# A change to a kernel

A Trainium2 kernel in raw Bass. Each change is traced through the code before it is run; then its result is given, and at the end why.

## The inputs

From the reference program:

~~~python
D_MODEL = 1024
BATCH = 1
SEQ = 128
DEPTH = 1
DEC_BATCH = 1
DEC_SEQ = 128
PAST_LEN = 128
GRID_W = 64
D_S5 = 768
S5_H = 16
N_S5_GROUPS = D_S5 // S5_H
S5_STATE = 64
D_FNET = D_MODEL - D_S5
N_FNET_GROUPS = 4
FNET_GW = D_FNET // N_FNET_GROUPS
N_EXPERTS = 32
TOP_K = 4
D_FF = D_MODEL
SWIGLU_LIMIT = 7.0
SWIGLU_ALPHA = 1.702
RMS_EPS = 1e-6
DT_MIN = 1e-3
DT_MAX = 1e-1
POS_TEMP = 10000.0
kernel_name = 'hymba_s5_fnet_moe_diffusion_step'
_drawn_inputs = setup_inputs
def setup_inputs(seed: int = 0) -> dict:
    key = jax.random.key(seed)
    ks = jax.random.split(key, 32)
    f32 = jnp.float32
    def nrm(k, shape, scale):
        return scale * jax.random.normal(k, shape, f32)
    G, P, H, E, D = N_S5_GROUPS, S5_STATE, S5_H, N_EXPERTS, D_MODEL
    lam_im = jnp.broadcast_to(jnp.pi * jnp.arange(P, dtype=f32), (DEPTH, 2, G, P)) + nrm(ks[7], (DEPTH, 2, G, P), 0.01)
    return {
        'x_prompt': nrm(ks[0], (BATCH, SEQ, D), 1.0),
        'x_sample': nrm(ks[1], (DEC_BATCH, DEC_SEQ, D), 1.0),
        'c': nrm(ks[2], (DEC_BATCH, D), 1.0),
        'state_s5_re': nrm(ks[3], (DEC_BATCH, DEPTH, 2, G, P), 0.3),
        'state_s5_im': nrm(ks[4], (DEC_BATCH, DEPTH, 2, G, P), 0.3),
        'c_ctx': nrm(ks[5], (D,), 1.0),
        'w_ada': nrm(ks[6], (DEPTH, D, 6 * D), D ** -0.5),
        'b_ada': nrm(ks[8], (DEPTH, 6 * D), 0.01),
        'norm1_g': 1.0 + nrm(ks[9], (DEPTH, D), 0.02),
        'w_in': nrm(ks[10], (DEPTH, D, D), D ** -0.5),
        's5_lam_re': -0.5 + nrm(ks[11], (DEPTH, 2, G, P), 0.01),
        's5_lam_im': lam_im,
        's5_log_dt': jax.random.uniform(ks[12], (DEPTH, 2, G), f32, math.log(DT_MIN), math.log(DT_MAX)),
        's5_b_re': nrm(ks[13], (DEPTH, 2, G, P, H), (2 * H) ** -0.5),
        's5_b_im': nrm(ks[14], (DEPTH, 2, G, P, H), (2 * H) ** -0.5),
        's5_c_re': nrm(ks[15], (DEPTH, 2, G, H, P), (2 * P) ** -0.5),
        's5_c_im': nrm(ks[16], (DEPTH, 2, G, H, P), (2 * P) ** -0.5),
        's5_d': nrm(ks[17], (DEPTH, D_S5), 1.0),
        's5_w_glu': nrm(ks[18], (DEPTH, D_S5, D_S5), D_S5 ** -0.5),
        'w_fnet': nrm(ks[19], (DEPTH, N_FNET_GROUPS, FNET_GW, FNET_GW), FNET_GW ** -0.5),
        'w_out': nrm(ks[20], (DEPTH, D, D), D ** -0.5),
        'norm2_g': 1.0 + nrm(ks[21], (DEPTH, D), 0.02),
        'w_router': nrm(ks[22], (DEPTH, D, E), D ** -0.5),
        'b_router': nrm(ks[23], (DEPTH, E), 0.01),
        'w_gate': nrm(ks[24], (DEPTH, E, D, D_FF), D ** -0.5),
        'b_gate': nrm(ks[25], (DEPTH, E, D_FF), 0.01),
        'w_up': nrm(ks[26], (DEPTH, E, D, D_FF), D ** -0.5),
        'b_up': nrm(ks[27], (DEPTH, E, D_FF), 0.01),
        'w_down': nrm(ks[28], (DEPTH, E, D_FF, D), D_FF ** -0.5),
        'b_down': nrm(ks[29], (DEPTH, E, D), 0.01),
        'norm_f_g': 1.0 + nrm(ks[30], (D,), 0.02),
    }
def setup_inputs(seed=0):
    import zlib
    import numpy as np
    out = dict(_drawn_inputs(seed))
    spreads = {}
    factors = {'s5_lam_re': 3.835,
     'b_router': 3.139,
     'b_gate': 8.0,
     'b_up': 8.0,
     'b_down': 8.0,
     'norm_f_g': 2.764}
    for name, (base, spread) in spreads.items():
        noise = np.random.default_rng([zlib.crc32(name.encode()), seed]).standard_normal(out[name].shape)
        drawn = base * np.exp(spread * noise) if base else spread * noise
        out[name] = __import__('jax').numpy.asarray(drawn.astype(out[name].dtype))
    for name, factor in factors.items():
        out[name] = (out[name] * factor).astype(out[name].dtype)
    return out
~~~

## The kernel

This version passes the check below. Parts that the changes do not touch are left out, as marked.

~~~python
import math
from contextlib import ExitStack
import numpy as np
import concourse.bass as bass
from concourse import mybir
F32 = mybir.dt.float32
BF16 = mybir.dt.bfloat16
I32 = mybir.dt.int32
ALU = mybir.AluOpType
ACT = mybir.ActivationFunctionType
AX = mybir.AxisListType
P = 128
D = 1024
L = 128
KD = D // P
CH = 4
NC = L // CH
G = 48
NP = G // 2
HS = 16
ST = 64
# ... lines 22 to 28 left out
HALF = 512
QU = D // 4
MODW = 256
# ... lines 32 to 37 left out
NSLOT = 12
SCRATCH = 1024
_C = {}
# ... lines 41 to 43 left out
    _C[_n] = (_w, _w + _k)
    _w += _k
CW = _w
def constant_tile(w_fnet):
# ... lines 48 to 60 left out
    tt = CH * (r % NC) + r // NC
# ... lines 62 to 70 left out
    wf = np.zeros((P, 2, P), np.float32)
# ... lines 72 to 92 left out
def laid_out(x):
# ... lines 94 to 102 left out
    rows = np.concatenate([x['b_ada'][0].reshape(6, 4, MODW), x['norm1_g'][0].reshape(1, 4, MODW),
# ... lines 104 to 112 left out
    return [("constants", constant_tile(x['w_fnet'])), ("positions", position_table()),
            ("tokens", token_rows(x['x_prompt'][0], x['x_sample'][0])), ("params", params), ("b", bt), ("c", ct),
            ("rows", rows), ("skip", skip.reshape(2, HS, NP * HS)), ("w_ada", w_ada), ("w_in5", by_partition(x['w_in'][0][:, :DS5], KD)),
            ("w_inf", by_partition(x['w_in'][0][:, DS5:], KD)),
            ("w_glu", by_partition(w_glu, NCT)), ("w_out", by_partition(w_out, KD)),
            ("biases", np.tile(biases, (3, 1))), ("w_router", by_partition(x['w_router'][0], KD)),
# ... lines 119 to 125 stand in the diff
        SLOT = 4 * D * 4
        RING = BASE
        A_OFF = RING + 3 * SLOT
        B_OFF = A_OFF + 25344
        C_OFF = B_OFF + 24576
        W_OFF = C_OFF + 24576
        D_OFF = W_OFF + 18432
        U_OFF = D_OFF + 30720
        X_OFF = RING + 11 * SLOT
        HT_OFF = X_OFF + 8192
        F_OFF = RING + NSLOT * SLOT
        def at(name, off, shape, dt=F32):
            n = int(np.prod(shape[1:])) * (2 if dt == BF16 else 4)
            assert off + n <= 229344, name
            return nc.alloc_sbuf_tensor_at(name, shape, dt, offset=off)
        ring = [at(f"ring{i}", RING + i * SLOT, [P, 4, D]) for i in range(NSLOT)]
# ... lines 142 to 148 stand in the diff
        pos = at("pos", B_OFF + 12288, [P, 2, D])
        h_tok = at("h_tok", B_OFF + 12288, [P, 2, D])
        uc = at("uc", B_OFF + 12288, [64, G, CH, HS])
        KK = at("KK", B_OFF, [P, 5, NP, HS])
        ufT = at("ufT", B_OFF + 7680, [P, 2, 2, L])
# ... lines 154 to 163 left out
        h_mid = at("h_mid", RING + 12288, [P, D])
        bb = at("bb", W_OFF, [P, 2, G, 3, HS])
        wglu = at("wglu", W_OFF, [P, NCT, DS5])
        ca = at("ca", D_OFF, [P, 2, 5, G, HS])
        wout = at("wout", RING + SLOT, [P, NCT, D])
        wout_f = (at("wout_f0", F_OFF + 8192, [P, D]), at("wout_f1", HT_OFF, [P, D]))
# ... lines 170 to 178 stand in the diff
        Fj = at("Fj", F_OFF + 1024, [P, 2, CH, G])
# ... lines 180 to 187 stand in the diff
        bias3 = at("bias3", F_OFF + 8192, [96, 3, D], BF16)
        CO = F_OFF + 8192 + 6144
        cst = at("cst", CO, [P, CW])
        CB = CO + _C["triu"][0] * 4
        otmp = at("otmp", CO + _C["ccbd"][0] * 4, [P, HALF])
# ... lines 193 to 198 left out
        MD = CO + CW * 4
        mod = at("mod", MD, [P, 6 * MODW])
# ... lines 201 to 211 left out
        GA = MD + 6 * MODW * 4
        fso = at("fso", MD + 2048, [G, 2, P])
        gains = at("gains", GA, [P, 2, MODW])
# ... lines 215 to 230 left out
        ss = at("ss", GA + 3584 + 192, [P, 8])
# ... lines 232 to 237 left out
        yo = at("yo", RING + SLOT, [P, 2, D])
        sq_end = at("sq_end", RING + SLOT + 8192, [P, 4, HALF])
        def C(name, rows=slice(None)):
            a, b = _C[name]
            return cst[rows, a:b]
        ps = ctx.enter_context(nc.psum_tensor("ps", [P, 8, HALF], F32))
        mods_dram = nc.dram_tensor("mod_rows_kept", [2, 3, D], F32, kind="Internal").ap()
        S = {}
        def sem(name):
            if name not in S:
                S[name] = ctx.enter_context(nc.semaphore(name))
# ... lines 249 to 257 stand in the diff
        for n_, k_ in STAGES:
            first[n_] = len(bank_of)
            for i_ in range(k_ if isinstance(k_, int) else len(k_)):
                b_ = len(bank_of) % NB if isinstance(k_, int) else k_[i_]
                bank_of.append(b_)
                turn_of.append(uses[b_])
                uses[b_] += 1
        bank_full = sem("bank_full")
        bank_drained = [sem(f"bank_drained{b}") for b in range(8)]
        def bank(stage, i=0):
            return ps[:, bank_of[first[stage] + i], :]
        def claim(pe, stage, i=0):
            n = first[stage] + i
            if turn_of[n]:
                pe.wait_ge(bank_drained[bank_of[n]], turn_of[n])
            return bank(stage, i)
        def filled(eng, stage, i=0):
            eng.wait_ge(bank_full, first[stage] + i + 1)
            return bank(stage, i)
        def drained(ins, stage, i=0):
            ins.then_inc(bank_drained[bank_of[first[stage] + i]], 1)
        def emptied(eng, stage, i=0):
            n = first[stage] + i
            eng.wait_ge(bank_drained[bank_of[n]], turn_of[n] + 1)
        OUT = [[ps[:, dq, tau * QU:(tau + 1) * QU] for dq in range(4)] for tau in range(2)]
        def out_half(h):
# ... lines 284 to 291 stand in the diff
            early_home[u_], early_turn[u_] = h_, seen[h_]
            seen[h_] += 1
        early_in = [sem(f"early_in{i}") for i in range(5)]
# ... lines 295 to 301 stand in the diff
        def mod_bank(j):
# ... lines 303 to 315 stand in the diff
        last_in = [sem(f"last_expert_row{k}_in") for k in range(4)]
        unit_in = [[sem(f"{turn}_expert_{u}_in") for u in UNITS] for turn in ("even", "odd")]
        unit_used = [sem(f"expert_{u}_used") for u in UNITS]
# ... lines 319 to 335 left out
        def _(sp):
            def load(dst, src, s):
                sp.dma_start(dst, src).then_inc(sem(s), 16)
            def early(unit):
                h, turn = early_home[unit], early_turn[unit]
                if turn:
                    sp.wait_ge(early_used[h], turn)
# ... lines 343 to 364 stand in the diff
                load(skip[r0:r0 + 16, :, :].rearrange("p k h -> p (k h)"), skip_d[g2], "skip_in")
            load(wrt[:, :, :].rearrange("p k e -> p (k e)"), w_router, "route_in")
            sp.wait_ge(early_used[SPARE], 1)
            for r in range(2):
                load(ca[:, r, 0, :, :].rearrange("p g h -> p (g h)"), c_d[:, r * G * HS:(r + 1) * G * HS], "c_in")
            early((2, 0))
            sp.wait_ge(bank_full, first["u1b"] + 1)
            for unit in ((2, 1), (3, 0), (3, 1), (4, 0)):
                early(unit)
            sp.wait_ge(bank_full, first["uf"] + 1)
# ... lines 375 to 386 left out
            sp.wait_ge(bank_full, first["yf"] + 1)
# ... lines 388 to 391 left out
            for i in (1, 2):
                sp.wait_ge(early_used[i], seen[i])
# ... lines 394 to 407 left out
            sp.wait_ge(early_used[0], seen[0])
# ... lines 409 to 412 left out
            sp.wait_ge(bank_full, first["y"] + 3)
            prefetch(0, 0)
            sp.wait_ge(sem("bias_ready"), 1)
            sp.wait_ge(bank_full, first["zT"] + 3)
            prefetch(0, 1)
            sp.wait_ge(sem("yc_ready"), 3)
            sp.wait_ge(bank_full, first["fin"] + 1)
            prefetch(0, 2)
            prefetch(1, 0)
            sp.wait_ge(bank_full, first["o3"] + 1)
# ... lines 423 to 426 left out
            sp.wait_ge(bank_full, first["lg1"] + 1)
# ... lines 428 to 459 left out
            load_half(w_down[0, NE - 1], 1, 0)
            sp.wait_ge(unit_used[0], rounds_before(NE - 1))
            load(gfs[:, :], norm_f_g, "gainf_in")
            sp.wait_ge(unit_used[3], done)
            for k in range(4):
                sp.dma_start(ring[HOME[1][2][1]][:, k, :],
# ... lines 466 to 474 stand in the diff
            chunks = b[rows].rearrange("p (c x) -> p c x", x=16)
            return copy(SL[rows, 1:NC + 1, r, at0:at0 + 16], chunks[:, ::-1, :] if d else chunks)
        def uc_out(copy, b, tau, n, jj):
            return copy(uc[:, 24 * n:24 * n + 24, 2 * tau + jj, :],
                        b[64 * jj:64 * jj + 64, 0:384].rearrange("p (g h) -> p g h", h=HS))
        def zt_out(copy, b, kb):
            return copy(zT[:, 2 * kb:2 * kb + 2, :].rearrange("p g (j x) -> p j g x", j=CH),
                        b.rearrange("p (j g x) -> p j g x", j=CH, g=2))
        def one_stream(a, s):
            return a.rearrange("p (a s c) -> p a s c", s=2, c=NC)[:, :, s, :]
        def state_rows(copy, t, d):
            rows = slice(64 * d, 64 * d + 64)
            chunks = slice(NC - 1 - t, NC - 5 - t if t < NC - 4 else None, -1) if d else slice(t, t + 4)
            return copy(SC[rows, :, :, :, :].rearrange("p r g k (s c) -> p (r g k s) c", c=NC)[:, :, chunks],
                        SL[rows, t:t + 4, :, :].rearrange("p t r x -> p (r x) t"))
        @block.gpsimd
        def _(pool):
            pool.memset(pos[:, :, :], 0.0).then_inc(sem("cleared"), 1)
# ... lines 493 to 501 stand in the diff
            for g2 in range(2):
                r0 = 64 * g2 + 32
                pool.tensor_tensor(KK[r0:r0 + 16, 0, :, :], KK[r0:r0 + 16, 0, :, :], skip[r0:r0 + 16, :, :], ALU.add)\
                    .then_inc(sem("skip_added"), 1)
            for jj in range(CH):
# ... lines 507 to 519 left out
            for tau in range(2):
                if tau:
                    pool.wait_ge(sem("h2_ready"), 2)
                    for b_ in range(2):
                        h = slice(b_ * HALF, (b_ + 1) * HALF)
                        pool.wait_ge(sem("x2_ready"), 3 + b_)
                        pool.tensor_tensor(h_mid[:, h], x_tok[:, tau, h], rb[:, 2, h], ALU.mult).then_inc(sem("hg_ready"), 1)
                else:
                    pool.wait_ge(sem("x2_ready"), 2)
                    pool.tensor_tensor(h_mid[:, :], x_tok[:, tau, :], rb[:, 2, :], ALU.mult).then_inc(sem("hg_ready"), 1)
                for b_ in range(2):
                    pool.wait_ge(sem("hr_ready"), 2 if tau == 0 else 3 + b_)
# ... lines 532 to 540 left out
        def _(pe):
            ident = C("ident")
            def tr(out, src):
                k = src.shape[0]
# ... lines 545 to 559 stand in the diff
                if j == 1:
                    pe.wait_ge(early_used[early_home[j, b_]], early_turn[j, b_] + 1)
                    pe.sem_inc(sem("mod_filled"), 1)
                    return
                for q in range(4):
                    ins = pe.matmul(out[32 * q:32 * q + 32, :], ident[:, 32 * q:32 * q + 32], mod[:, j * MODW:(j + 1) * MODW],
                                    start=False, stop=True, skip_group_check=True)
                ins.then_inc(sem("mod_filled"), 1)
            def gt_bank(r, stage, i, at):
# ... lines 569 to 572 left out
                full(ins)
            def turn_rows(b, j):
                for k in range(2):
# ... lines 576 to 588 stand in the diff
            pe.wait_ge(sem("h_ready"), 2)
            for i in range(4):
                b = claim(pe, "hT", i)
# ... lines 592 to 596 left out
            pe.wait_ge(sem("mod_rows"), 1)
            b = claim(pe, "m1T")
            full(turn_rows(b[:, 0:256], 1))
            def project(n, tau, b, ready):
                for k in range(KD):
                    if tau == 0:
                        if n == 0 and k % 4 == 0:
                            pe.wait_ge(sem(f"w5_in{k // 4}"), 16)
                        pe.wait_ge(sem(ready), 2 * k + 2)
                    ins = pe.matmul(b[:, 0:384], hT[:, k, tau * P:(tau + 1) * P], w5[:, k, n * 384:(n + 1) * 384],
# ... lines 607 to 620 stand in the diff
            for i in range(2):
                gt_bank(0, "gt0b", i, 2 + i)
            b = claim(pe, "su")
            pe.wait_ge(sem("shift_turned"), 1)
            for kk in range(2):
                for q in range(4):
                    k = 2 * q + kk
                    ins = pe.matmul(b[32 * q:32 * q + 32, 0:384], shift_cols[:, 2 * k:2 * k + 32], w5[:, k, 0:384],
                                    start=(kk == 0), stop=(kk == 1), skip_group_check=True)
            full(ins)
# ... lines 631 to 636 stand in the diff
            pe.wait_ge(sem("gm_ready"), 2)
# ... lines 638 to 643 stand in the diff
                for n in range(8):
# ... lines 645 to 652 stand in the diff
            for kb in range(3):
                for r in range(2):
                    banks = [claim(pe, "loc", 4 * kb + 2 * r + g2) for g2 in range(2)]
                    for n in range(8):
                        k = 8 * kb + n
                        for g2 in range(2):
                            rows = slice(64 * g2, 64 * g2 + 64)
                            o = banks[g2].rearrange("p (c n s) -> p n s c", n=8, s=2)
                            ins = pe.matmul(o[:, n], GT[rows, r, k, :], U[rows, k, :].rearrange("p (s c) -> p s c", c=NC),
                                            start=True, stop=True)
                            if n == 7:
# ... lines 664 to 669 stand in the diff
                for k in range(KD):
                    ins = pe.matmul(b[:, t * 256:(t + 1) * 256], wfn[:, k, t * P:(t + 1) * P], hT[:, k, :],
                                    start=(k == 0), stop=(k == KD - 1))
            full(ins)
            mod_half(3, 1)
            pe.wait_ge(sem("ca_ready"), 1)
            pe.wait_ge(sem("ufT_ready"), 1)
            pe.wait_ge(sem("m12_ready"), 1)
            m12 = cst[:, _C["ccbd"][0]:_C["ccbd"][0] + 512]
# ... lines 679 to 723 left out
            for kb in range(3):
                b = claim(pe, "y", kb)
                for kk in range(8):
                    k = 8 * kb + kk
                    for g2 in range(2):
                        rows = slice(64 * g2, 64 * g2 + 64)
                        pe.matmul(b[rows, kk * 64:(kk + 1) * 64], U[rows, k, :], T[rows, :, k, :],
                                  start=(kk == 0), stop=False, skip_group_check=True)
            pe.wait_ge(sem("states_laid"), NC // 2)
# ... lines 733 to 774 left out
            pe.wait_ge(sem("state"), NC)
# ... lines 776 to 855 left out
            def scatter(r):
                pe.wait_ge(sem("ys_ready"), r + 2)
                pe.wait_ge(sem("selT_ready"), 2 * r + 4)
                for tau in range(2):
                    for dq in range(4):
                        rows = slice(32 * dq, 32 * dq + 32)
# ... lines 862 to 912 left out
            for bb_ in range(8):
                if uses[bb_]:
                    pe.wait_ge(bank_drained[bb_], uses[bb_])
# ... lines 916 to 934 left out
        def _(act):
            def copy_signal(dst, src, stage, i, s):
                drained(act.copy(dst, src), stage, i)
                emptied(act, stage, i)
                act.sem_inc(sem(s), 1)
            act.wait_ge(sem("params_in"), 16)
            act.activation(sc[:, 1, :], PT[:, 192:240], ACT.Exp).then_inc(sem("dt_ready"), 1)
            act.wait_ge(sem("er_ready"), 1)
            act.activation(sc[:, 4, :], sc[:, 3, :], ACT.Exp).then_inc(sem("mag_ready"), 1)
# ... lines 944 to 962 stand in the diff
                return a.rearrange("p (k g) -> p g k", g=2).unsqueeze(3).broadcast_to([P, 2, NP, 2])
            def a4(x, r):
                return a4c[:, x, r, :].rearrange("p (g k s) -> p g k s", g=2, s=2)
            act.copy(a4(0, 0), per_stream(Ap[:, 0, 4, :])).then_inc(sem("tables_laid"), 1)
# ... lines 967 to 985 stand in the diff
                emptied(act, stage, i)
                act.sem_inc(sem("GT_ready"), 1)
            act.wait_ge(sem("tables_laid"), 6)
            act.wait_ge(sem("cleared"), 6)
            act.wait_ge(sem("gm_ready"), 1)
            fwd, bwd = slice(0, 64), slice(64, 128)
            for x in (0, 2):
                act.copy(bb[fwd, 0, :, x, :], gm[fwd, 0, :, 3, :]).then_inc(sem("bb_laid"), 1)
            for x in (1, 2):
                act.copy(bb[bwd, 0, :, x, :], gm[bwd, 0, :, 0, :]).then_inc(sem("bb_laid"), 1)
            def shift_columns(k):
                for s in range(2):
                    x = one_stream(hT[:, k, :], s)
                    act.activation(x, x, ACT.Identity, bias=shift_cols[:, 2 * k + s:2 * k + s + 1]).then_inc(sem("hT_shifted"), 1)
            act.wait_ge(sem("mod_filled"), 2)
            act.copy(mod[:, 0:MODW], mod_bank(0)).then_inc(sem("shift_row"), 1)
# ... lines 1002 to 1017 left out
            def uc_halves(n, tau, stage, i):
                b = filled(act, stage, i)
                uc_out(act.copy, b, tau, n, 0).then_inc(sem("uc_ready"), 1)
                drained(uc_out(act.copy, b, tau, n, 1), stage, i)
# ... lines 1022 to 1029 left out
            act.copy(bb[fwd, 1, :, 0, :], gm[fwd, 1, :, 3, :]).then_inc(sem("bb_laid"), 1)
            act.copy(bb[bwd, 1, :, 1, :], gm[bwd, 1, :, 0, :]).then_inc(sem("bb_laid"), 1)
            act.mul(bb[fwd, 1, :, 2, :], gm[fwd, 1, :, 3, :], -1.0).then_inc(sem("bb_laid"), 1)
            act.mul(bb[bwd, 1, :, 2, :], gm[bwd, 1, :, 0, :], -1.0).then_inc(sem("bb_laid"), 1)
# ... lines 1034 to 1036 left out
            for i in range(3):
                b = filled(act, "U", i)
                copy_signal(U[:, 8 * i:8 * i + 8, :], b.rearrange("p (k x) -> p k x", x=TC), "U", i, "U_ready")
            for i in range(12):
                loc_out(act.copy, filled(act, "loc", i), i, 0).then_inc(sem("loc_ready_act"), 1)
            def mod_sum(j):
# ... lines 1043 to 1048 stand in the diff
                ins = act.copy(ufT[:, t, :, :].rearrange("p s (j c) -> p s j c", c=NC),
                               b[:, t * 256:(t + 1) * 256].rearrange("p (j s c) -> p s j c", s=2, c=NC))
            drained(ins, "uf")
            emptied(act, "uf")
            act.sem_inc(sem("ufT_ready"), 1)
            def lay_states(t, halves=(0, 1)):
                act.wait_ge(sem("state"), t + 3)
                for d in halves:
                    state_rows(act.copy, t, d).then_inc(sem("states_laid"), 1)
# ... lines 1058 to 1078 left out
            for kb in range(3):
                b = filled(act, "y", kb)
                drained(act.activation(Zg[:, kb, :, :].rearrange("p j (k h) -> p k j h", h=HS),
# ... lines 1082 to 1091 left out
            for kb in range(3):
                b = filled(act, "zT", kb)
                drained(zt_out(act.copy, b, kb), "zT", kb)
                emptied(act, "zT", kb)
                act.sem_inc(sem("zT_ready"), 1)
            act.copy(lgr[:, NE:NE + 2], C("eye", slice(0, 2))[:, 0:2]).then_inc(sem("lgr_ready"), 1)
            act.wait_ge(sem("lgr_full"), 1)
            act.copy(lgr[:, 0:NE], ps[0:2, 5, 0:NE]).then_inc(sem("lgr_ready"), 1)
            for i in range(3):
                if i == 2:
                    act.wait_ge(sem("lgc_full"), 1)
                    act.copy(lgc[:, :], ps[:, 5, 256:256 + NE + 2]).then_inc(sem("lgc_ready"), 1)
                b = filled(act, "glu", i)
                drained(act.activation(ycT[:, 2 * i:2 * i + 2, :], b.rearrange("p (t x) -> p t x", x=256), ACT.Sigmoid),
# ... lines 1106 to 1110 left out
            act.copy(gate2[0][:, :], b[:, 0:QU]).then_inc(sem("gate2_ready"), 1)
            drained(act.copy(gate2[1][:, :], b[:, QU:2 * QU]), "g2")
# ... lines 1113 to 1123 left out
            def norm2(tau):
                act.wait_ge(sem("x2_ready"), 2 * tau + 2)
                act.activation(h2[:, tau, :], x_tok[:, tau, :], ACT.Square, scale=D ** -0.5, accum_out=ss[:, tau:tau + 1])\
                    .then_inc(sem("ss_ready"), 1)
                act.wait_ge(sem("ss_ready"), 3 + tau)
                act.activation(ss[:, 4 + tau:5 + tau], ss[:, tau:tau + 1], ACT.Sqrt, bias=EPS).then_inc(sem("rms_ready"), 1)
            def scale_row(tau):
                act.wait_ge(sem("rs_ready"), tau + 2)
                for b_ in range(2):
                    h = slice(b_ * HALF, (b_ + 1) * HALF)
                    act.wait_ge(sem("hg_ready"), 1 if tau == 0 else 2 + b_)
                    act.mul(h_mid[:, h], h_mid[:, h], ss[:, 6 + tau:7 + tau]).then_inc(sem("hr_ready"), 1)
# ... lines 1136 to 1143 left out
            for dq in range(4):
                act.wait_ge(bank_drained[dq], uses[dq])
# ... lines 1146 to 1149 left out
            def empty_x(r):
                act.wait_ge(sem("gathered"), r + 1)
                act.copy(Xs[:, :], pX).then_inc(sem("Xs_ready"), 1)
            empty_x(0)
            act.wait_ge(sem("X_turned"), 1)
            act.copy(XT[:, :, :], pT.rearrange("p (n x) -> p n x", x=P)).then_inc(sem("XT_ready"), 1)
# ... lines 1156 to 1167 left out
            for tau in range(2):
                for h in range(2):
                    if h or tau:
                        act.wait_ge(sem("xg_ready"), 2 * tau + h)
                    act.activation(sq_end[:, 2 * tau + h, :].rearrange("p (q c) -> p q c", q=2), out_half(h)[:, :, tau, :], ACT.Square,
                                   scale=D ** -0.5, accum_out=rsm[:, tau, h:h + 1]).then_inc(sem("ss_ready"), 1)
# ... lines 1174 to 1182 stand in the diff
            n_ = [0]
            def link(ins):
                n_[0] += 1
                ins.then_inc(sem("dve_chain"), 1)
                dve.wait_ge(sem("dve_chain"), n_[0])
            def tt(o, a, b_, op):
                link(dve.tensor_tensor(o, a, b_, op))
# ... lines 1190 to 1223 left out
            def cmul(ore, oim, ar, ai, br, bi, t):
                tt(ore, ar, br, ALU.mult)
                tt(t, ai, bi, ALU.mult)
                tt(ore, ore, t, ALU.subtract)
                tt(oim, ar, bi, ALU.mult)
                tt(t, ai, br, ALU.mult)
# ... lines 1230 to 1245 stand in the diff
            tt(v(13), v(13), v(10), ALU.mult)
            tt(v(14), A(1, 1), v(0), ALU.mult)
# ... lines 1248 to 1268 stand in the diff
            dve.sem_inc(sem("gm_ready"), 1)
            tt(gm[:, 1], wr, bi, ALU.mult)
            tt(prod[:, :, :, :], wi, br, ALU.mult)
            tt(gm[:, 1], gm[:, 1], prod[:, :, :, :], ALU.add)
            dve.sem_inc(sem("gm_ready"), 1)
            dve.wait_ge(sem("c_in"), 32)
            dve.wait_ge(sem("tables_laid"), 6)
# ... lines 1276 to 1294 left out
            for i in range(12):
                link(loc_out(dve.tensor_copy, filled(dve, "loc", i), i, 1))
                dve.wait_ge(sem("loc_ready_act"), i + 1)
                dve.sem_inc(bank_drained[bank_of[first["loc"] + i]], 1)
            def both(step):
                return SL[:, step, :, :]
            for step in range(NC):
# ... lines 1302 to 1304 left out
                dve.tensor_tensor(both(step + 1), both(step + 1), scan_p[:, :, :], ALU.add).then_inc(sem("state"), 1)
                dve.wait_ge(sem("state"), step + 1)
            state_rows(dve.tensor_copy, NC - 4, 1).then_inc(sem("states_laid"), 1)
# ... lines 1308 to 1323 left out
            def residual(tau, dh, stage, i=0):
# ... lines 1325 to 1327 left out
                dve.sem_inc(bank_drained[bank_of[first[stage] + i]], 1)
                tt(x_tok[:, tau, h], x_tok[:, tau, h], otmp[:, :], ALU.add)
                dve.sem_inc(sem("x2_ready"), 1)
            def scales(tau):
                dve.wait_ge(sem("rms_ready"), 2 + tau)
                link(dve.reciprocal(ss[:, 6 + tau:7 + tau], ss[:, 4 + tau:5 + tau]))
                dve.sem_inc(sem("rs_ready"), 1)
                tt(rsm[:, tau, :], lgc[:, NE:NE + 2], ss[:, 6 + tau:7 + tau].broadcast_to([P, 2]), ALU.mult)
            def logits(tau):
# ... lines 1337 to 1341 left out
                dve.sem_inc(bank_drained[bank_of[first[f"lg{tau}"]]], 1)
# ... lines 1343 to 1359 left out
            dve.sem_inc(bank_drained[bank_of[first["xT2"]]], 1)
# ... lines 1361 to 1378 left out
            dve.sem_inc(bank_drained[bank_of[first["rk"]]], 1)
# ... lines 1380 to 1385 left out
            dve.sem_inc(bank_drained[bank_of[first["cu"]]], 1)
# ... lines 1387 to 1398 left out
            dve.sem_inc(bank_drained[bank_of[first["tb"]]], 1)
# ... lines 1400 to 1421 left out
            with dve.Fori(0, total) as R:
# ... lines 1423 to 1447 left out
                dve.scalar_tensor_tensor(out=g2x[:, :], in0=gate2[1][:, :], scalar=slot_s[:, 1:2], in1=g2x[:, :],
                                         op0=ALU.mult, op1=ALU.add).then_inc(sem("g2x_ready"), 1)
# ... lines 1450 to 1454 left out
            def with_gain(tau, h):
                cols = slice(h * HALF, (h + 1) * HALF)
                dve.tensor_tensor(yo[:, tau, cols].rearrange("p (q c) -> p q c", q=2), out_half(h)[:, :, tau, :],
                                  gfs[:, cols].rearrange("p (q c) -> p q c", q=2), ALU.mult).then_inc(sem("xg_ready"), 1)
            def mean_square(tau):
                dve.wait_ge(sem("ss_ready"), 6 + 2 * tau)
                tt(ss[:, tau:tau + 1], rsm[:, tau, 0:1], rsm[:, tau, 1:2], ALU.add)
                dve.sem_inc(sem("ms_ready"), 1)
            def finish(tau):
                dve.wait_ge(sem("rms_ready"), 4 + tau)
                link(dve.reciprocal(ss[:, 6 + tau:7 + tau], ss[:, 4 + tau:5 + tau]))
                dve.wait_ge(sem("xg_ready"), 2 * tau + 2)
                link(dve.tensor_scalar(yo[:, tau, :], yo[:, tau, :], ss[:, 6 + tau:7 + tau], None, ALU.mult))
                dve.sem_inc(sem("y_ready"), 1)
            with_gain(0, 1)
            dve.wait_ge(sem("ss_ready"), 5)
            with_gain(0, 0)
# ... lines 1472 to 1482 stand in the diff
    nc = bacc.Bacc("TRN2", target_bir_lowering=False, num_devices=1, dynamic_dma_scratch_size=SCRATCH)
    arrays, args = {}, []
    for name, a in laid_out({k: np.asarray(v) for k, v in inputs.items()}):
        a = np.ascontiguousarray(a)
        arrays[f"in_{name}"] = a
        args.append(nc.dram_tensor(f"in_{name}", a.shape, mybir.dt.from_np(a.dtype), kind="ExternalInput").ap())
    for i, shape in enumerate(_OUTS):
# ... lines 1490 to 1493 stand in the diff
~~~

## The check

Each version is built for the chip and then run in the instruction-level simulator with its race detector on. The run must end, and the outputs must be finite and agree with the reference within bounds. A version can fail by a data race, a semaphore race, a deadlock, NaN or inf, wrong values, a read of memory that it has not written, or a refusal by the build. The simulator fills memory that was never written with NaN and refuses most reads of bytes that still belong to an earlier tile. The race detector takes semaphore waits and drains, with what follows from them, as order. Queue order serves between TensorE's matmuls and transposes, except in the row-tile case below; on another engine it does not order a compute instruction's write after an earlier compute instruction's read, whatever the distance. It also counts as data races, when nothing orders them, two engines on one PSUM bank and 32-partition quadrant, reads included; two matmuls from different row tiles of one tiling mode into one bank and quadrant; and two Pool instructions in which different Q7 cores both read or both write the same 16 partitions, the cores being counted from each operand's start partition. A wait on an engine's compute instruction covers its earlier compute instructions. Most reads of SBUF or PSUM bytes last written under another tensor's name are refused, padding included.

## Change 1, to the kernel above

~~~diff
--- before.py
+++ after.py
@@ -119,7 +119,7 @@
             ("b_router", x['b_router']), ("w_gate", x['w_gate']), ("w_up", x['w_up']), ("w_down", down),
             ("norm_f_g", np.tile(x['norm_f_g'], (P, 1)))]
 def build(nc, cst_d, pos_d, x_d, params_d, b_d, c_d, rows_d, skip_d, w_ada, w_in5, w_inf, w_glu, w_out, biases, w_router,
-          b_router, w_gate, w_up, w_down, norm_f_g, y_prompt, y_sample, new_re, new_im):
+          b_router, w_gate, w_up, w_down, norm_f_g, y_rows, new_re, new_im):
     ctx = ExitStack()
     with ctx:
         BASE = 128 + SCRATCH
@@ -142,7 +142,7 @@
         HOME = (((9, 10), (5, 6), (3, 4)), ((7, 8), (1, 2), (11, 0)))
         pairs = {a: at(f"pair{a}", RING + a * SLOT, [P, KD, D]) for a in (1, 3, 5, 7, 9)}
         spare = at("spare", D_OFF, [P, 4, D])
-        spare_w = at("spare_w", W_OFF, [P, 4, D])
+        spare_c = at("spare_c", C_OFF, [P, 4, D])
         gm = at("gm", A_OFF, [P, 2, G, CH, HS])
         SL = at("SL", A_OFF, [P, NC + 1, 2, 2 * G])
         prod = at("prod", B_OFF, [P, G, CH, HS])
@@ -170,9 +170,9 @@
         U = at("U", U_OFF, [P, NP, TC])
         scan_p = at("scan_p", U_OFF + 6144, [P, 2, 2 * G])
         x_tok = at("x_tok", X_OFF, [P, 2, D])
-        sc = at("sc", HT_OFF, [P, 16, G])
-        Ap = at("Ap", HT_OFF + 3072, [P, 2, 5, G])
-        P4 = at("P4", HT_OFF + 4992, [P, 2, CH, G])
+        sc = at("sc", U_OFF, [P, 16, G])
+        Ap = at("Ap", U_OFF + 3072, [P, 2, 5, G])
+        P4 = at("P4", U_OFF + 4992, [P, 2, CH, G])
         hT = at("hT", HT_OFF, [P, KD, 256])
         ycT = at("ycT", HT_OFF, [P, KD, 256])
         PT = at("PT", F_OFF, [P, 256])
@@ -180,8 +180,8 @@
         Aj = at("Aj", F_OFF + 2560, [P, 2, CH, G])
         a4c = at("a4c", F_OFF + 4096, [P, 2, 2, 2 * G])
         scan_w = at("scan_w", F_OFF + 5632, [P, 2, 2, 2 * G])
-        scale_cols = at("scale_cols", F_OFF, [P, 2 * KD])
-        shift_cols = at("shift_cols", F_OFF + 64, [P, 48])
+        scale_cols = at("scale_cols", F_OFF + 7168, [P, 2 * KD])
+        shift_cols = at("shift_cols", F_OFF + 7232, [P, 48])
         shift_u = at("shift_u", U_OFF, [P, 384])
         h2 = at("h2", F_OFF, [P, 2, D])
         Bt = at("Bt", F_OFF + 8192, [P, 2, G, HS])
@@ -249,9 +249,9 @@
             return S[name]
         N_T = 10
         NB = 5
-        STAGES = (("m12", (0,)), ("hT", (1, 2, 3, 4)), ("m1T", (7,)), ("gt0a", (2, 3)), ("m1Tb", (7,)), ("gt0b", (4, 6)), ("su", (5,)),
-                  ("gt0c", (2, 3)), ("u0", (0, 1)), ("u1a", (4,)), ("gt1", (2, 3, 6, 2, 3, 6)), ("u1b", (5,)), ("U", 3),
-                  ("loc", 12), ("uf", 1), ("Z", 2), ("K", 4), ("yf", 1), ("y", (4, 6, 7)),
+        STAGES = (("hT", (1, 2, 3, 4)), ("m1T", (7,)), ("gt0a", (2, 3)), ("m1Tb", (7,)), ("gt0b", (4, 6)), ("su", (5,)),
+                  ("gt0c", (2, 3)), ("u0", (0, 1)), ("u1a", (4,)), ("gt1", (2, 3, 6, 2, 3, 6)), ("u1b", (5,)),
+                  ("U", (0, 1, 2)), ("loc", (3, 4, 0, 1, 2, 3, 4, 0, 1, 2, 3, 4)), ("m12", (0,)), ("uf", (1,)), ("Z", 2), ("K", 4), ("yf", 1), ("y", (4, 6, 7)),
                   ("zT", (4, 6, 7)), ("glu", (4, 6, 7)), ("fin", (5,)), ("g2", (4,)), ("o", (0, 1, 2)), ("xT0", (5, 6)), ("lg0", (4,)), ("xT1", (5,)),
                   ("o3", (3,)), ("xT2", (6,)), ("lg1", (7,)), ("rk", (5,)), ("cu", (7,)), ("tb", (4,)))
         first, bank_of, turn_of, uses = {}, [], [], [0] * 8
@@ -284,8 +284,8 @@
             return ps[:, 2 * h:2 * h + 2, :].rearrange("p q (t c) -> p q t c", t=2)
         pG, pU, pX, pY = (ps[:, b, 0:QU] for b in (4, 5, 6, 7))
         pA, pS, pT = (ps[:, b, QU:2 * QU] for b in (4, 5, 6))
-        SPARE, SPARE_W = 3, 4
-        EARLY = (((1, 0), 2), ((1, 1), SPARE), ((0, 0), SPARE_W), ((0, 1), 2), ((2, 0), 2), ((2, 1), 0), ((3, 0), 2), ((3, 1), 0),
+        SPARE, SPARE_C = 3, 4
+        EARLY = (((1, 0), 2), ((1, 1), SPARE), ((0, 0), SPARE_C), ((0, 1), 2), ((2, 0), 2), ((2, 1), 0), ((3, 0), 2), ((3, 1), 0),
                  ((4, 0), 2), ((4, 1), 1), ((5, 0), 0), ((5, 1), 2))
         early_home, early_turn, seen = {}, {}, [0] * 5
         for u_, h_ in EARLY:
@@ -295,7 +295,7 @@
         early_used = [sem(f"early_used{i}") for i in range(5)]
         def early_tile(unit):
             h = early_home[unit]
-            return spare if h == SPARE else spare_w if h == SPARE_W else ring[h]
+            return spare if h == SPARE else spare_c if h == SPARE_C else ring[h]
         def early_wait(eng, unit):
             eng.wait_ge(early_in[early_home[unit]], 16 * (early_turn[unit] + 1))
             return early_tile(unit)
@@ -303,13 +303,8 @@
             b, col = ((5, 0), (7, 0), (6, 0), (6, 1), (7, 0), (5, 0))[j]
             return ps[:, b, col * MODW:(col + 1) * MODW]
         block = ctx.enter_context(nc.Block())
-        def tok_rows(j, s):
-            b = (j % 2) * 64 + s * 32
-            return slice(b, b + 32), j // 2
-        def store_tokens(eng, j):
-            for s, t in ((0, y_prompt), (1, y_sample)):
-                rows, tau = tok_rows(j, s)
-                eng.dma_start(t[0].rearrange("(c j) d -> j c d", j=CH)[j], yo[rows, tau, :]).then_inc(sem("y_out"), 16)
+        def store_tokens(eng, tau):
+            eng.dma_start(y_rows[tau], yo[:, tau, :]).then_inc(sem("y_out"), 16)
         W3 = (w_gate, w_up, w_down)
         UNITS = ("gate", "up", "down", "down_end")
         LAST = NE // 2 - 1
@@ -343,22 +338,24 @@
                 sp.dma_start(early_tile(unit)[:, :, :].rearrange("p k c -> p (k c)"), w_ada[unit[0], unit[1]])\
                     .then_inc(early_in[h], 16)
             load(PT[:, :], params_d, "params_in")
-            load(cst[:, :], cst_d, "cst_in")
+            load(cst[:, 0:P], cst_d[:, 0:P], "ident_in")
             load(x_tok[:, :, :].rearrange("p t d -> p (t d)"), x_d, "x_in")
             sp.wait_ge(sem("cleared"), 1)
             for j in range(2):
                 load(pos[64 * j + 32:64 * j + 64, :, :].rearrange("p t d -> p (t d)"), pos_d[j], "pos_in")
             early((1, 0))
-            early((1, 1))
-            load(Bt[:, :, :, :].rearrange("p r g h -> p (r g h)"), b_d, "b_in")
             sp.wait_ge(sem("cleared"), 4)
             for s in range(2):
                 load(mod[s:P:32, :], rows_d[:, 0:6 * MODW], "rows_in")
                 load(gains[s:P:32, :, :].rearrange("q n i -> q (n i)"), rows_d[:, 6 * MODW:8 * MODW], "rows_in")
+            early((1, 1))
             for h in range(2):
                 load(w5[:, 4 * h:4 * h + 4, :].rearrange("p k c -> p (k c)"), w_in5[:, 4 * h * DS5:4 * (h + 1) * DS5], f"w5_in{h}")
+                if h == 0:
+                    load(Bt[:, :, :, :].rearrange("p r g h -> p (r g h)"), b_d, "b_in")
             early((0, 0))
             early((0, 1))
+            load(cst[:, P:CW], cst_d[:, P:CW], "cst_in")
             load(wfn[:, :, :].rearrange("p k c -> p (k c)"), w_inf, "wfn_in")
             for g2 in range(2):
                 r0 = 64 * g2 + 32
@@ -466,9 +463,8 @@
                              w_down[0, NE - 1].rearrange("(p b k) c -> b p k c", p=P, b=2)[1][:, k, :])\
                     .then_inc(last_in[k], 16)
             sp.wait_ge(sem("y_ready"), 1)
-            for j in (0, 1):
-                store_tokens(sp, j)
-            sp.wait_ge(sem("y_out"), 16 * 8)
+            store_tokens(sp, 0)
+            sp.wait_ge(sem("y_out"), 16 * 2)
         def loc_out(copy, b, i, d):
             kb, r, g2 = i // 4, i // 2 % 2, i % 2
             at0, rows = g2 * G + 16 * kb, slice(64 * d, 64 * d + 64)
@@ -493,9 +489,7 @@
             pool.memset(cs[:, :], 0.0).then_inc(sem("cleared"), 1)
             pool.memset(mod[:, :], 0.0).then_inc(sem("cleared"), 1)
             pool.memset(gains[:, :, :], 0.0).then_inc(sem("cleared"), 1)
-            pool.wait_ge(sem("mod_rows"), 1)
             pool.memset(shift_cols[:, :], 0.0).then_inc(sem("cleared"), 1)
-            pool.wait_ge(early_used[SPARE_W], 1)
             pool.memset(bb[:, :, :, :, :], 0.0).then_inc(sem("cleared"), 1)
             pool.wait_ge(sem("skip_in"), 32)
             pool.wait_ge(sem("KK_ready"), 4)
@@ -545,15 +539,17 @@
                 return pe.transpose(out, src, ident[0:k, 0:k])
             def full(ins):
                 ins.then_inc(bank_full, 1)
-            def mod_half(j, b_):
+            def mod_half(j, b_, ks=range(4)):
                 out = mod_bank(j)
                 w = early_wait(pe, (j, b_))
-                for k in range(4):
+                for k in ks:
                     kk = 4 * b_ + k
                     for q in range(4):
                         ins = pe.matmul(out[32 * q:32 * q + 32, :], cs[:, 2 * kk:2 * kk + 32],
                                         w[:, k, q * MODW:(q + 1) * MODW], start=(kk == 0), stop=(kk == 7 and j == 1),
                                         skip_group_check=True)
+                if ks[-1] < 3:
+                    return
                 ins.then_inc(early_used[early_home[j, b_]], 1)
                 if b_ == 0:
                     return
@@ -576,13 +572,7 @@
                     c0 = j * MODW + k * P
                     ins = tr(b[:, k * P:(k + 1) * P], mod[:, c0:c0 + P])
                 return ins
-            pe.wait_ge(sem("cst_in"), 16)
-            b = claim(pe, "m12")
-            for t in range(2):
-                wf = C("wfbd")[:, t * P:(t + 1) * P]
-                pe.matmul(b[:, t * 256:t * 256 + P], C("ccbd"), wf, start=True, stop=True)
-                ins = pe.matmul(b[:, t * 256 + P:(t + 1) * 256], C("nscbd"), wf, start=True, stop=True)
-            full(ins)
+            pe.wait_ge(sem("ident_in"), 16)
             pe.wait_ge(sem("cs_ready"), 1)
             mod_half(1, 0)
             mod_half(1, 1)
@@ -607,14 +597,13 @@
                                     start=(k == 0), stop=(n == 1 and k == KD - 1), skip_group_check=True)
                 return ins
             u0 = [claim(pe, "u0", tau) for tau in range(2)]
-            project(0, 0, u0[0], "hT_scaled")
+            for tau in range(2):
+                project(0, tau, u0[tau], "hT_scaled")
             mod_half(0, 0)
-            project(0, 1, u0[1], "hT_scaled")
-            pe.wait_ge(sem("rows_in"), 16 * 4)
-            mod_half(0, 1)
             pe.wait_ge(sem("gm_ready"), 1)
             for i in range(2):
                 gt_bank(0, "gt0a", i, i)
+            mod_half(0, 1)
             pe.wait_ge(sem("shift_row"), 1)
             b = claim(pe, "m1Tb")
             full(turn_rows(b[:, 0:256], 0))
@@ -631,6 +620,7 @@
             for i in range(2):
                 gt_bank(0, "gt0c", i, 4 + i)
             pe.wait_ge(sem("shift_u_ready"), 1)
+            pe.wait_ge(sem("cst_in"), 16)
             for tau in range(2):
                 full(pe.matmul(u0[tau][:, 0:384], C("ssel"), shift_u[:, :], start=False, stop=True, skip_group_check=True))
             full(project(1, 0, claim(pe, "u1a"), "hT_shifted"))
@@ -638,6 +628,8 @@
             for i in range(6):
                 gt_bank(1, "gt1", i, i)
             full(project(1, 1, claim(pe, "u1b"), "hT_shifted"))
+            emptied(pe, "gt1", 5)
+            mod_half(2, 0, range(0, 2))
             pe.wait_ge(sem("uc_ready"), 8)
             for i in range(3):
                 b = claim(pe, "U", i)
@@ -645,8 +637,7 @@
                     k = 8 * i + n
                     ins = tr(b[:, n * 64:(n + 1) * 64], uc[:, 2 * k:2 * k + 2, :, :].rearrange("p g j h -> p (g j h)"))
                 full(ins)
-            emptied(pe, "gt1", 5)
-            mod_half(2, 0)
+            mod_half(2, 0, range(2, 4))
             pe.wait_ge(sem("U_ready"), 3)
             pe.wait_ge(sem("GT_ready"), 12)
             pe.wait_ge(sem("bb_ready"), 1)
@@ -664,6 +655,12 @@
                                 full(ins)
             mod_half(2, 1)
             mod_half(3, 0)
+            b = claim(pe, "m12")
+            for t in range(2):
+                wf = C("wfbd")[:, t * P:(t + 1) * P]
+                pe.matmul(b[:, t * 256:t * 256 + P], C("ccbd"), wf, start=True, stop=True)
+                ins = pe.matmul(b[:, t * 256 + P:(t + 1) * 256], C("nscbd"), wf, start=True, stop=True)
+            full(ins)
             pe.wait_ge(sem("wfn_in"), 16)
             b = claim(pe, "uf")
             for t in range(2):
@@ -944,19 +941,30 @@
             act.activation(sc[:, 15, 0:16], PT[:, 240:256], ACT.Sigmoid).then_inc(sem("sig_ready"), 1)
             act.wait_ge(sem("angle_ready"), 1)
             act.activation(sc[:, 8:10, :], sc[:, 6:8, :], ACT.Sin).then_inc(sem("sin_ready"), 1)
-            act.wait_ge(sem("pos_added"), 1)
             for tau in range(2):
+                act.wait_ge(sem("pos_added"), tau + 1)
                 act.activation(h_tok[:, tau, :], x_tok[:, tau, :], ACT.Square, scale=D ** -0.5, accum_out=ss[:, tau:tau + 1])\
                     .then_inc(sem("ss_ready"), 1)
             act.wait_ge(sem("ss_ready"), 2)
             act.activation(ss[:, 4:6], ss[:, 0:2], ACT.Sqrt, bias=EPS).then_inc(sem("rms_ready"), 1)
+            act.wait_ge(sem("rs_ready"), 1)
+            for tau in range(2):
+                act.mul(h_tok[:, tau, :], x_tok[:, tau, :], ss[:, 6 + tau:7 + tau]).then_inc(sem("h_ready"), 1)
             act.wait_ge(sem("powers"), 1)
             act.copy(P4[0:64, :, :, :], Ap[0:64, :, 3::-1, :]).then_inc(sem("P4_ready"), 1)
             act.copy(P4[64:128, :, :, :], Ap[64:128, :, 0:4, :]).then_inc(sem("P4_ready"), 1)
-            act.wait_ge(sem("rs_ready"), 1)
-            for tau in range(2):
-                act.mul(h_tok[:, tau, :], x_tok[:, tau, :], ss[:, 6 + tau:7 + tau]).then_inc(sem("h_ready"), 1)
-            copy_signal(cst[:, _C["ccbd"][0]:_C["ccbd"][0] + 512], filled(act, "m12"), "m12", 0, "m12_ready")
+            def turned(stage, cols):
+                b = filled(act, stage)[:, 0:256].rearrange("p (k q r) -> p k q r", k=2, q=4)
+                drained(act.copy(cols.rearrange("p (q k s) -> p k q s", k=2, s=2), b[:, :, :, 0:2]), stage)
+                emptied(act, stage)
+            turned("m1T", scale_cols[:, :])
+            for k in range(KD):
+                b = filled(act, "hT", k // 2)[:, (k % 2) * 256:(k % 2 + 1) * 256]
+                for s in range(2):
+                    act.mul(one_stream(hT[:, k, :], s), one_stream(b, s), scale_cols[:, 2 * k + s:2 * k + s + 1]).then_inc(sem("hT_scaled"), 1)
+                if k % 2 == 1:
+                    act.wait_ge(sem("hT_scaled"), 2 * k + 2)
+                    act.sem_inc(bank_drained[bank_of[first["hT"] + k // 2]], 1)
             act.copy(Aj[0:64, :, :, :], Ap[0:64, :, 1:5, :]).then_inc(sem("tables_laid"), 1)
             act.copy(Aj[64:128, :, :, :], Ap[64:128, :, 4:0:-1, :]).then_inc(sem("tables_laid"), 1)
             def per_stream(a):
@@ -967,19 +975,6 @@
             act.copy(a4(0, 1), per_stream(Ap[:, 0, 4, :])).then_inc(sem("tables_laid"), 1)
             act.copy(a4(1, 0), per_stream(Ap[:, 1, 4, :])).then_inc(sem("tables_laid"), 1)
             act.mul(a4(1, 1), per_stream(Ap[:, 1, 4, :]), -1.0).then_inc(sem("tables_laid"), 1)
-            def turned(stage, cols):
-                b = filled(act, stage)[:, 0:256].rearrange("p (k q r) -> p k q r", k=2, q=4)
-                drained(act.copy(cols.rearrange("p (q k s) -> p k q s", k=2, s=2), b[:, :, :, 0:2]), stage)
-                emptied(act, stage)
-            act.wait_ge(sem("tables_laid"), 6)
-            turned("m1T", scale_cols[:, :])
-            for k in range(KD):
-                b = filled(act, "hT", k // 2)[:, (k % 2) * 256:(k % 2 + 1) * 256]
-                for s in range(2):
-                    act.mul(one_stream(hT[:, k, :], s), one_stream(b, s), scale_cols[:, 2 * k + s:2 * k + s + 1]).then_inc(sem("hT_scaled"), 1)
-                if k % 2 == 1:
-                    act.wait_ge(sem("hT_scaled"), 2 * k + 2)
-                    act.sem_inc(bank_drained[bank_of[first["hT"] + k // 2]], 1)
             def gt_out(r, stage, i, at):
                 b = filled(act, stage, i)
                 drained(act.copy(GT[:, r, 4 * at:4 * at + 4, :], b.rearrange("p (k x) -> p k x", x=P)), stage, i)
@@ -1043,6 +1038,7 @@
                 act.wait_ge(sem("mod_filled"), max(j, 3) + 1)
                 act.activation(mod[:, j * MODW:(j + 1) * MODW], mod_bank(j), ACT.Identity, bias=1.0 if j == 4 else 0.0)\
                     .then_inc(sem("mod_sums"), 1)
+            copy_signal(cst[:, _C["ccbd"][0]:_C["ccbd"][0] + 512], filled(act, "m12"), "m12", 0, "m12_ready")
             act.wait_ge(sem("ca_ready"), 1)
             b = filled(act, "uf")
             for t in range(2):
@@ -1174,9 +1170,8 @@
                 act.wait_ge(sem("ms_ready"), tau + 1)
                 act.activation(ss[:, 4 + tau:5 + tau], ss[:, tau:tau + 1], ACT.Sqrt, bias=EPS).then_inc(sem("rms_ready"), 1)
             act.wait_ge(sem("y_ready"), 2)
-            for j in (2, 3):
-                store_tokens(act, j)
-            act.wait_ge(sem("y_out"), 16 * 8)
+            store_tokens(act, 1)
+            act.wait_ge(sem("y_out"), 16 * 2)
             act.wait_ge(sem("state_out"), 64)
         @block.vector
         def _(dve):
@@ -1230,16 +1225,17 @@
                 tt(oim, oim, t, ALU.add)
             dve.wait_ge(sem("x_in"), 16)
             dve.wait_ge(sem("pos_in"), 32)
-            tt(x_tok[:, :, :], x_tok[:, :, :], pos[:, :, :], ALU.add)
-            dve.sem_inc(sem("pos_added"), 1)
+            for tau in range(2):
+                tt(x_tok[:, tau, :], x_tok[:, tau, :], pos[:, tau, :], ALU.add)
+                dve.sem_inc(sem("pos_added"), 1)
             cmul(A(0, 2), A(1, 2), A(0, 1), A(1, 1), A(0, 1), A(1, 1), v(5))
             cmul(A(0, 3), A(1, 3), A(0, 2), A(1, 2), A(0, 1), A(1, 1), v(5))
+            dve.wait_ge(sem("rms_ready"), 1)
+            link(dve.reciprocal(ss[:, 6:8], ss[:, 4:6]))
+            dve.sem_inc(sem("rs_ready"), 1)
             cmul(A(0, 4), A(1, 4), A(0, 2), A(1, 2), A(0, 2), A(1, 2), v(5))
             dve.sem_inc(sem("powers"), 1)
             link(dve.tensor_scalar(v(12), A(0, 1), -1.0, None, ALU.add))
-            dve.wait_ge(sem("rms_ready"), 1)
-            link(dve.reciprocal(ss[:, 6:8], ss[:, 4:6]))
-            dve.sem_inc(sem("rs_ready"), 1)
             tt(v(13), v(12), v(0), ALU.mult)
             tt(v(5), A(1, 1), li, ALU.mult)
             tt(v(13), v(13), v(5), ALU.add)
@@ -1248,21 +1244,18 @@
             tt(v(5), v(12), li, ALU.mult)
             tt(v(14), v(14), v(5), ALU.subtract)
             tt(v(14), v(14), v(10), ALU.mult)
+            dve.wait_ge(sem("mod_filled"), 1)
+            dve.wait_ge(sem("rows_in"), 16 * 4)
+            scale_row = mod[:, MODW:2 * MODW]
+            tt(scale_row, mod_bank(1), scale_row, ALU.add)
+            link(dve.scalar_tensor_tensor(out=scale_row, in0=scale_row, scalar=1.0, in1=gains[:, 0, :], op0=ALU.add, op1=ALU.mult))
+            dve.sem_inc(sem("mod_rows"), 1)
             dve.wait_ge(sem("P4_ready"), 2)
             bc = lambda a: a.unsqueeze(1).broadcast_to([P, CH, G])
             cmul(Fj[:, 0], Fj[:, 1], bc(v(13)), bc(v(14)), P4[:, 0], P4[:, 1], sc[:, 5:9, :])
             dve.wait_ge(sem("b_in"), 16)
             wr, wi = (Fj[:, r, :, :].rearrange("p j g -> p g j").unsqueeze(3).broadcast_to([P, G, CH, HS]) for r in range(2))
             br, bi = (Bt[:, r, :, :].unsqueeze(2).broadcast_to([P, G, CH, HS]) for r in range(2))
-            def mod_rows(j, gain=None):
-                dve.wait_ge(sem("mod_filled"), 1)
-                m = mod[:, j * MODW:(j + 1) * MODW]
-                tt(m, mod_bank(j), m, ALU.add)
-                if gain is not None:
-                    link(dve.scalar_tensor_tensor(out=m, in0=m, scalar=1.0, in1=gains[:, gain, :], op0=ALU.add, op1=ALU.mult))
-                dve.sem_inc(sem("mod_rows"), 1)
-            dve.wait_ge(sem("rows_in"), 16 * 4)
-            mod_rows(1, 0)
             tt(gm[:, 0], wr, br, ALU.mult)
             tt(prod[:, :, :, :], wi, bi, ALU.mult)
             tt(gm[:, 0], gm[:, 0], prod[:, :, :, :], ALU.subtract)
@@ -1472,11 +1465,10 @@
             mean_square(0)
             with_gain(1, 1)
             finish(0)
-            dve.wait_ge(sem("ss_ready"), 7)
+            mean_square(1)
             with_gain(1, 0)
-            mean_square(1)
             finish(1)
-_OUTS = [(1, L, D), (1, L, D), (1, 1, 2, G, ST), (1, 1, 2, G, ST)]
+_OUTS = [(2, P, D), (1, 1, 2, G, ST), (1, 1, 2, G, ST)]
 def kernel(**inputs):
     import concourse.bacc as bacc
     from concourse.bass_utils import run_bass_kernel_spmd
@@ -1490,4 +1482,6 @@
         args.append(nc.dram_tensor(f"out_{i}", shape, F32, kind="ExternalOutput").ap())
     build(nc, *args)
     r = run_bass_kernel_spmd(nc, [arrays], core_ids=[0])
-    return tuple(r.results[0][f"out_{i}"] for i in range(len(_OUTS)))
+    out = [r.results[0][f"out_{i}"] for i in range(len(_OUTS))]
+    tokens = np.asarray(out[0]).reshape(2, 2, 2, NC, D).transpose(2, 3, 0, 1, 4).reshape(2, 1, L, D)
+    return tokens[0], tokens[1], out[1], out[2]
~~~

### Trace

1. The diff, in order.
- `build` takes `y_rows` in place of two token outputs.
- `spare_w` at `W_OFF` becomes `spare_c` at `C_OFF`.
- `sc`, `Ap`, `P4` go from `HT_OFF` to `U_OFF`.
- `scale_cols` and `shift_cols` go to `F_OFF + 7168` and `F_OFF + 7232`.
- `STAGES` puts `m12` after `loc` and fixes the banks of `U`, `loc`, `uf`.
- Stores become one DMA per tau on `y_out`.
- SP splits the `cst` load (`ident_in`, `cst_in`) and moves the `(1, 1)` and `Bt` loads.
- Pool loses two waits.
- PE: `mod_half` gets `ks`; `project`, `mod_half(0, 1)`, `mod_half(2, 0)` and `m12` move; a `rows_in` wait goes.
- ACT reorders norm 1, the `hT` scaling, the tables and the `m12` copy.
- DVE splits the position add, moves the reciprocal and the scale row, and reorders the tail.
- The host reshapes the tokens.

2. Addresses. `BASE` is 1152, so `A_OFF` = 50304, `B_OFF` = 75648, `C_OFF` = 100224, `W_OFF` = 124800, `D_OFF` = 143232, `U_OFF` = 173952, `X_OFF` = 181376, `HT_OFF` = 189568, `F_OFF` = 197760. `sc` takes 3072 bytes, `Ap` 1920 and `P4` 1536, ending at `U_OFF` + 6528, inside the 7424 bytes before `X_OFF`. `ca` ends at 143232 + 30720 = 173952, exactly `U_OFF`. `scan_w` ends at `F_OFF` + 7168, where `scale_cols` begins; `shift_cols` ends at 7424, before `Bt` at 8192. `spare_c` ends at 116608, before `W_OFF`.

3. Can `shift_u` or `U` overwrite live `sc` or `Ap`? `shift_u` covers 1536 bytes, rows 0 to 7 of `sc`. Its source is stage `su`, which PE issues after `gm_ready` 1. DVE gives that after `cmul(Fj...)`, whose temporary is `sc[:, 5:9]`; the `gm` products read only `Fj` and `Bt`. `Ap` is last read in the printed lines by ACT's six table copies, and `act.wait_ge(sem("tables_laid"), 6)` stands before the `U` copies. `P4` is finished with at the `Fj` product. Hidden lines 1276 to 1294 are not shown; the old layout put `hT` over `sc` even sooner, so nothing printed needs it there.

4. `hT` is now scaled before the tables are laid. Its 8192 bytes at `HT_OFF` no longer hold `Ap` or `P4`, so the old `tables_laid` wait is not needed for it.

5. Who owns `C_OFF`? Its tiles are declared in left-out lines. `GT` of 24576 bytes would fit there. If it does, PE finishes with `spare_c` in `mod_half(0, 0)`, ahead of `gt0a`, and ACT writes `GT` only after `filled(act, "gt0a", ...)`. A wait on a later PE instruction covers that read. `(0, 0)` has turn 0.

6. Pool without its waits: `bb` at `W_OFF` no longer holds a weight tile, and `shift_cols` no longer overlies `PT`. The counts are `pos` 1, `cs` 2, `mod` 3, `gains` 4, `shift_cols` 5, `bb` 6; ACT's wait for 6 precedes its `bb` copies and comes ahead of its later column writes.

7. The removed `pe.wait_ge(sem("rows_in"), 16 * 4)` guarded `mod[:, 0:MODW]` in `mod_half(0, 1)`. PE still waits `mod_rows` 1, and DVE gives it after its own `rows_in` 64. Closed through DVE.

8. Could the new order deadlock? DVE: position adds, two `cmul`, `rms_ready`, `rs_ready`, `powers`, `mod_filled` 1, `mod_rows`, `P4_ready`. ACT: squares, `rms_ready`, wait `rs_ready`, `h_ready`, wait `powers`, `P4_ready`, then `m1T`. PE: `mod_half(1, 0)`, `mod_half(1, 1)`, `h_ready` 2, `hT`, `mod_rows`, `m1T`. Each wait has a producer that comes earlier in this chain. SP reaches `(1, 1)` after `cleared` 4, which Pool gives unconditionally. `(0, 1)` waits for `early_used[2]` 1 from `mod_half(1, 0)`, which needs only `ident_in`, `cs_ready` and its weights.

9. Late constants. PE waits `cst_in` before `C("ssel")`, and `m12` follows that. The earlier uses printed are `ident`; that it occupies columns 0 to 127 rests on left-out lines 41 to 43.

10. Position split: `h_tok` overlies `pos`. ACT's square for tau 0 writes only row 0 after `pos_added` 1, while DVE reads `pos[:, 1, :]`, 4096 bytes on. Tau 1 waits for 2. No overlap.

11. `bank_full` order: PE issues `hT` (4), `m1T`, `gt0a`, `m1Tb`, `gt0b`, `su`, `gt0c`, `u0`, `u1a`, `gt1`, `u1b`, `U`, `loc`, `m12`, `uf`, as in `STAGES`. The counts are 23 before `U`, 26 before `loc`, 38 before `m12`, 40 before `Z`; 40 % 5 = 0, so `Z` keeps banks 0 and 1.

12. `loc` uses row tiles 0-63 and 64-127. Its pairs are (3, 4), (0, 1), (2, 3), (4, 0), (1, 2), (3, 4): each differs inside the pair. Reuse, such as bank 3 at index 5 after index 0, goes through `claim`. `m12` claims bank 0 after index 7, `uf` bank 1 after index 8. ACT drains `m12` after its twelve `loc` copies and needs nothing later from PE.

13. Split `mod_half(2, 0)`: trips k = 0, 1 return before the increment since `ks[-1]` is 1; k = 2, 3 increment `early_used` once. `start` holds only at kk 0. Bank 6 is emptied of `gt1` 5 first, and `U` uses banks 0 to 2, so its partial sum stays intact. `mod_half(0, 1)` likewise resumes bank 5 after `gt0a` in banks 2 and 3. The Trainium skill says the clearing flag reaches only the written bank and quadrants.

14. Tail. ACT reads half 1 of tau 1 after `xg_ready` 3, from `with_gain(1, 1)`; `ss_ready` becomes 8. `mean_square(1)` waits for 8, so the following `with_gain(1, 0)` cannot meet an ACT read of banks 0 and 1. `finish(1)` still waits `xg_ready` 4.

15. Stores: 16 per queue, and both wait for 32, the full total. Partition is 64·(j % 2) + 32·s + c and tau is j // 2; `transpose(2, 3, 0, 1, 4)` gives s, c, tau, j % 2, so the token is 4c + j. That matches the old store.

16. Forecast: no fault follows from the printed lines. The riskiest new access is the reuse of `U_OFF` by `shift_u` over `sc`, closed by PE's `gm_ready` wait before `su`. What remains open is the left-out layout at `C_OFF` and the column order of `cst`.

Verdict before the run: it passes the check (chance of passing: 83 in 100).

### Result

The version passed the check. It also gave the right result on a Trainium2 chip.

## Why change 1 passed

A near version failed with a data race:

~~~text
RaceCondition: Single-core race (core 0)
WRITE(hT_99) without proper synchronization with prior op READ(sc_96) which is DVE instruction #59, but this WRITE is only synchronized with DVE instructions through #53.
Prior Instruction I-3164 : DVE TensorTensor wait:S[dve_chain]>=58 out=[dt.float32@Fj_102_set+192:[[384, 128], [1, 192]]] in=[dt.float32@Fj_102_set+192:[[384, 128], [1, 192]], dt.float32@sc_96_set+240:[[768, 128], [1, 192]]] op=AluOpType.add  update:S[dve_chain]++1
[cut]
~~~

From that version to this one:

~~~diff
--- before.py
+++ after.py
@@ -171,7 +171,7 @@
         scan_p = at("scan_p", U_OFF + 6144, [P, 2, 2 * G])
         x_tok = at("x_tok", X_OFF, [P, 2, D])
-        sc = at("sc", HT_OFF, [P, 16, G])
-        Ap = at("Ap", HT_OFF + 3072, [P, 2, 5, G])
-        P4 = at("P4", HT_OFF + 4992, [P, 2, CH, G])
+        sc = at("sc", U_OFF, [P, 16, G])
+        Ap = at("Ap", U_OFF + 3072, [P, 2, 5, G])
+        P4 = at("P4", U_OFF + 4992, [P, 2, CH, G])
         hT = at("hT", HT_OFF, [P, KD, 256])
         ycT = at("ycT", HT_OFF, [P, KD, 256])
~~~

The tightest place is the scratch tile `sc`. ACT now scales `hT` right after `turned("m1T", ...)`, and that needs only DVE's `mod_rows`, which DVE signals before `cmul(Fj[:, 0], Fj[:, 1], ..., sc[:, 5:9, :])`. So `hT` may be written while DVE still uses `sc[:, 5:9]`.

With `sc = at("sc", HT_OFF, ...)` the two tiles share bytes: 5 × 192 = 960, inside the first `hT` columns. The near version's message is this pair: WRITE(hT_99) against READ(sc_96) by DVE instruction #59, an add into `Fj` whose second input starts at element 240 = 5 × 48 of `sc`, with the write ordered only after DVE #53. The three moved declarations are all that the two versions differ by.

With `sc = at("sc", U_OFF, ...)`, `hT` has no byte in common with `sc`, `Ap` or `P4`. The next printed user of `U_OFF`, `shift_u`, has its source in stage `su`, which PE issues after `pe.wait_ge(sem("gm_ready"), 1)`; DVE raises that after the `Fj` products, each chained by `link`. `U` is copied after `act.wait_ge(sem("tables_laid"), 6)`, past the last printed reads of `Ap`. The deciding rule is the check's: overlapping accesses by two engines, at least one of them a write, need a wait between them.

The trace in hindsight. The forecast was right. Steps 3 and 4 decided it: the move to `U_OFF`, and `hT` "no longer hold `Ap` or `P4`", though step 4 leaves out `sc`, the tile in the message.

Step 3's remark that "the old layout put `hT` over `sc` even sooner" holds: in the old order ACT scaled `hT` after its wait for `tables_laid` 6 and after `mod_rows`, which DVE raised after the `Fj` product but before the `gm` products, while `shift_u` now comes only after `gm_ready` 1.

Steps 3, 5 and 9 rested on left-out lines (DVE's after `tables_laid`, the tiles at `C_OFF`, the columns of `cst`). The simulator pass settles them for the check, and the chip gave the right result.

To carry over. When a write is released earlier by moving its signal ahead of other work, list every tile overlaid on its destination and check that their last readers still come before the signal, or that the tiles have been moved off those bytes.
